# A change to a kernel

A Trainium2 kernel in raw Bass. Each change is traced through the code before it is run; then its result is given, and at the end why.

## The inputs

From the reference program:

~~~python
D_MODEL = 1024
BATCH = 1
SEQ = 512
DEPTH = 1
HEAD_DIM = 64
RMS_EPS = 1e-6
DSWA_PATTERNS = ((128, 1), (512, 4), (2048, 16))
DSWA_HEADS_PER_GROUP = 4
DSWA_HEADS = len(DSWA_PATTERNS) * DSWA_HEADS_PER_GROUP
DSWA_BLOCK = 128
A_WIDTH = DSWA_HEADS * HEAD_DIM
GLA_HEADS = 4
GLA_DK = D_MODEL // 2 // GLA_HEADS
GLA_DV = D_MODEL // GLA_HEADS
GLA_GATE_RANK = 16
GLA_TAU = 16.0
GLA_CHUNK = 64
DSA_HEADS = 12
IDX_HEADS = 8
IDX_DIM = 64
IDX_TOPK = 256
DSA_QBLOCK = 128
REL_BUCKETS = 32
REL_MAX_DIST = 2048
N_BIAS_HEADS = DSWA_HEADS + DSA_HEADS
D_FF = -(-8 * D_MODEL // (3 * 256)) * 256
PLE_DIM = 256
_IN_WIDTHS = (
    A_WIDTH, A_WIDTH, A_WIDTH,
    GLA_HEADS * GLA_DK, GLA_HEADS * GLA_DK,
    GLA_HEADS * GLA_DV, GLA_HEADS * GLA_DV, GLA_GATE_RANK,
    DSA_HEADS * HEAD_DIM, HEAD_DIM, HEAD_DIM,
    IDX_HEADS * IDX_DIM, IDX_DIM, IDX_HEADS,
)
N_IN = sum(_IN_WIDTHS)
kernel_name = "hybrid_dswa_gla_dsa_gated_block"
_drawn_inputs = setup_inputs
def setup_inputs(seed: int = 0) -> dict:
    key = jax.random.key(seed)
    ks = iter(jax.random.split(key, 32))
    def nrm(shape, scale):
        return jax.random.normal(next(ks), shape, jnp.float32) * scale
    def gain(shape):
        return 1.0 + nrm(shape, 0.05)
    D = D_MODEL
    return {
        "x": nrm((BATCH, SEQ, D), 1.0),
        "p": nrm((DEPTH, BATCH, SEQ, PLE_DIM), 1.0),
        "rel_bias": nrm((REL_BUCKETS, N_BIAS_HEADS), 0.2),
        "norm_mix": gain((DEPTH, D)),
        "w_in": nrm((DEPTH, D, N_IN), D ** -0.5),
        "qn_a": gain((DEPTH, HEAD_DIM)),
        "kn_a": gain((DEPTH, HEAD_DIM)),
        "qn_c": gain((DEPTH, HEAD_DIM)),
        "kn_c": gain((DEPTH, HEAD_DIM)),
        "w_alpha2": nrm((DEPTH, GLA_GATE_RANK, GLA_HEADS * GLA_DK), GLA_GATE_RANK ** -0.5),
        "b_alpha": nrm((DEPTH, GLA_HEADS * GLA_DK), 0.1),
        "gla_norm": gain((DEPTH, GLA_DV)),
        "w_out_a": nrm((DEPTH, DSWA_HEADS_PER_GROUP * HEAD_DIM, D), (DSWA_HEADS_PER_GROUP * HEAD_DIM) ** -0.5),
        "w_out_b": nrm((DEPTH, GLA_HEADS * GLA_DV, D), (GLA_HEADS * GLA_DV) ** -0.5),
        "w_out_c": nrm((DEPTH, DSA_HEADS * HEAD_DIM, D), (DSA_HEADS * HEAD_DIM) ** -0.5),
        "w_gate": nrm((DEPTH, D, 3 * D), D ** -0.5),
        "b_gate": nrm((DEPTH, 3 * D), 0.1),
        "w_o": nrm((DEPTH, D, D), D ** -0.5),
        "norm_ffn": gain((DEPTH, D)),
        "w_ffn_gate": nrm((DEPTH, D, D_FF), D ** -0.5),
        "w_ffn_up": nrm((DEPTH, D, D_FF), D ** -0.5),
        "w_ffn_down": nrm((DEPTH, D_FF, D), D_FF ** -0.5),
        "norm_ple": gain((DEPTH, D)),
        "w_ple_gate": nrm((DEPTH, D, D), D ** -0.5),
        "w_ple_proj": nrm((DEPTH, PLE_DIM, D), PLE_DIM ** -0.5),
    }
def setup_inputs(seed=0):
    import zlib
    import numpy as np
    out = dict(_drawn_inputs(seed))
    spreads = {}
    factors = {'qn_a': 8.0,
     'kn_a': 8.0,
     'qn_c': 8.0,
     'kn_c': 8.0,
     'b_alpha': 3.862,
     'gla_norm': 3.583,
     'b_gate': 4.271,
     'norm_ple': 22.812,
     'rel_bias': 4.822}
    for name, (base, spread) in spreads.items():
        noise = np.random.default_rng([zlib.crc32(name.encode()), seed]).standard_normal(out[name].shape)
        drawn = base * np.exp(spread * noise) if base else spread * noise
        out[name] = __import__('jax').numpy.asarray(drawn.astype(out[name].dtype))
    for name, factor in factors.items():
        out[name] = (out[name] * factor).astype(out[name].dtype)
    return out
~~~

## The kernel

This version passes the check below. Parts that the changes do not touch are left out, as marked.

~~~python
from contextlib import ExitStack
import numpy as np
import concourse.bass as bass
from concourse import mybir
F32 = mybir.dt.float32
F32R = mybir.dt.float32r
ALU = mybir.AluOpType
ACT = mybir.ActivationFunctionType
P = 128
S = 512
D = 1024
KD = D // P
NT = S // P
HD = 64
# ... lines 15 to 19 left out
GH, GV, CH = 4, 256, 64
NCH = S // CH
TAU = 16.0
FF = 2816
KF = FF // P
PLE = 256
CW = 256
# ... lines 27 to 35 left out
def shape_tables():
# ... lines 37 to 49 left out
    ident = (p == f).astype(np.float32)
# ... lines 51 to 53 left out
    return onehot, mask, np.concatenate([ident, head_ones, hidden, chunk_causal, np.ones((P, P), np.float32)], 1)
def build(nc, t, out):
    ctx = ExitStack()
    with ctx:
        base = (nc.sbuf_base + 63) // 64 * 64
        place = [base]
        def sb(name, shape, dt, at=None):
            size = int(np.prod(shape[1:])) * 4
# ... lines 62 to 64 left out
            return nc.alloc_sbuf_tensor_at(name, shape, dt, offset=at)
        TB = 4 * S
# ... lines 67 to 69 left out
        hT = sb("hT", [P, KD, S], F32)
        u_hi = sb("u_hi", [P, KD, S], F32R)
        u_lo = sb("u_lo", [P, KD, S], F32R)
        region = place[0]
        s_hi = sb("s_hi", [P, KF, S], F32R)
        s_lo = sb("s_lo", [P, KF, S], F32R)
        place[0] += 10 * TB
        tables = sb("tables", [P, 5 * P], F32)
        ident, head_ones, hidden = (tables[:, i * P:(i + 1) * P] for i in range(3))
        chunk_causal, ones = tables[:, 3 * P:4 * P], tables[:, 4 * P:5 * P]
        vec = sb("vec", [P, 58], F32)
        gains, bg = vec[:, 0:24].rearrange("p (n k) -> p n k", n=3), vec[:, 24:48]
# ... lines 82 to 87 stand in the diff
        assert place[0] <= nc.sbuf_usable_end, (place[0], nc.sbuf_usable_end)
        def tile(name, i, n=1, shape=None):
            return nc.alloc_sbuf_tensor_at(name, shape or [P, int(n * S)], F32, offset=region + i * TB)
        x_in_sb = [tile(f"x_in_sb{t_}", 24 + 2 * t_, 2) for t_ in range(NT)]
        onehot_sb, mask_sb, rv_sb = tile("onehot_sb", 8, 2), tile("mask_sb", 10, 2), tile("rv_sb", 50, 2)
        relb_sb, vec_rows = tile("relb_sb", 12), tile("vec_rows", 13)
        sq = [tile("sq0", 44), tile("sq1", 45)]
        sq_sum, rstd = tile("sq_sum", 46), tile("rstd", 47)
        normed = [tile("normed0", 48), tile("normed1", 49)]
        qa = [tile(f"qa{i}", 2 + i) for i in range(6)]
        ka = [tile(f"ka{i}", 24 + i) for i in range(6)]
        va = tile("va", 44, 6, [P, NT, 768])
# ... lines 100 to 102 left out
        cv = nc.alloc_sbuf_tensor_at("cv", [P, NT, HD], F32, offset=region + 37 * TB + TB // 2)
# ... lines 104 to 106 left out
        bv = [tile(f"bv{i}", (24, 26, 28, 6)[i], 2) for i in range(NT)]
# ... lines 108 to 113 left out
        score = [None, tile("score1", 2), tile("score2", 3), tile("score3", 4)]
        relu = [tile("relu0", 52), tile("relu1", 53)]
        g_t = [tile(f"g_t{i}", (2, 3, 4, 5, 20, 21)[i]) for i in range(6)]
        g_state = [tile(f"g_state{i}", 16 + i, 1, [P, 2, GV]) for i in range(4)]
        g_reset = tile("g_reset", 9)
        part = [tile(f"part{d}", 38 + d if d < 6 else 46 + d) for d in range(KD)]
        gate_t = [tile("gate_t0", 8), tile("gate_t1", 30)]
# ... lines 121 to 133 stand in the diff
            u_hi_done u_lo_done hi_ready lo_ready w_used proj_done head_raw head_sq head_ss head_rstd head_normed
# ... lines 135 to 141 stand in the diff
        raw_in = [ctx.enter_context(nc.semaphore(f"raw_in{i}")) for i in range(2)]
        proj_free = [ctx.enter_context(nc.semaphore(f"proj_free{i}")) for i in range(4)]
        qk_free = [ctx.enter_context(nc.semaphore(f"qk_free{i}")) for i in range(2)]
        x_in = [ctx.enter_context(nc.semaphore(f"x_in{i}")) for i in range(NT)]
        bias_a_in = [ctx.enter_context(nc.semaphore(f"bias_a_in{i}")) for i in range(2)]
        bias_c_in = [ctx.enter_context(nc.semaphore(f"bias_c_in{i}")) for i in range(4)]
# ... lines 148 to 152 left out
        slots, groups, g_of = [], [], {}
# ... lines 154 to 156 left out
        def group(key, n, kind, x=None, c0=0, m=P, kc=KD, toks=None, nc_=None):
            g_of[key] = len(groups)
            groups.append(dict(slot=n, kind=kind, x=x, c0=c0, m=m, kc=kc, toks=toks, n=nc_))
        def u_tile(k):
            return u_hi[:, k, :], u_lo[:, k, :]
        def o_tile(i):
            return s_hi[:, i, :], s_lo[:, i, :]
# ... lines 164 to 177 left out
        n_ = slot(KD, 88, [(0, cols(w_in, O_AL, 16)), (16, cols(w_in, O_CV, HD)), (80, cols(w_in, O_IW, 8))])
# ... lines 179 to 181 left out
        n_ = slot(KD, CW, [(HD * i, cols(w_in, (O_CK, O_CK, O_IK, O_IK)[i], HD)) for i in range(4)])
# ... lines 183 to 192 left out
        n_ = slot(2, D, [(0, rows("w_out_a"))])
# ... lines 194 to 196 left out
        for j_ in range(4):
            for key, w, kc, x in (("gc", w_gate, KD, u_tile), ("yc", w_oc, 6, lambda k: o_tile(10 + k))):
                n_ = slot(kc, CW, [(0, cols(w, (2 * D if key == "gc" else 0) + CW * j_))])
# ... lines 200 to 203 left out
        for j_ in range(4):
            for key, w, x in (("gb", w_gate, u_tile), ("yb", w_ob, lambda k: o_tile(2 + k))):
                n_ = slot(KD, CW, [(0, cols(w, (D if key == "gb" else 0) + CW * j_))])
# ... lines 207 to 209 left out
        PRE_SLOTS, PRE_GROUPS = len(slots), len(groups)
# ... lines 211 to 213 left out
        uses, bank_of, use_of = [0] * 4, [], []
        for g, gr in enumerate(groups):
            b_ = g % 2 if g < T4_GROUPS else g % 4
# ... lines 217 to 228 left out
        FFN_N, DOWN_N = PRE_SLOTS, PRE_SLOTS + 2 * (FF // CW)
        DOWN_ROWS = ((0, 6), (6, 6), (12, 5), (17, 5))
        PLE_N = DOWN_N + 4 * (D // CW)
        FFN_G, DOWN_G = PRE_GROUPS, PRE_GROUPS + 4 * (FF // CW)
        PLE_G = DOWN_G + 2 * (D // CW)
        FI, DI = FF // CW, D // CW
# ... lines 235 to 245 left out
                eng.wait_ge(sem["proj_done"], last_group[n] + 1)
# ... lines 247 to 339 left out
        def _(pool):
            def lo(n, kc, width, i2=0):
                pool.wait_ge(sem["hi_ready"], i2 + (n + 1))
                r = slice(0, kc * width)
                pool.tensor_tensor(w_lo[n % 2][:, r], w_raw[n % 2][:, r], w_hi[n % 2][:, r].bitcast(F32),
                                   ALU.subtract).then_inc(sem["lo_ready"], 1)
# ... lines 346 to 354 left out
            for j in range(5):
                lo(PLE_N + j, *((2, D) if j == 0 else (KD, CW)))
        @block.scalar
        def _(act):
            own = [0]
            def link(ins):
                own[0] += 1
                ins.then_inc(sem["act_step"], 1)
                act.wait_ge(sem["act_step"], own[0])
            def hi(n, kc=None, width=None, i_landed=0):
                if kc is None:
                    kc, width = slots[n][:2]
                act.wait_ge(raw_in[n % 2], landed_value(n) + i_landed)
                r = slice(0, kc * width)
                act.copy(w_hi[n % 2][:, r], w_raw[n % 2][:, r]).then_inc(sem["hi_ready"], 1)
            def next_hi(g):
                n = groups[g]["slot"]
                if first_group[n] == g:
                    if n + 1 < PRE_SLOTS:
                        wait_slot_used(act, n - 1)
                        hi(n + 1)
                    else:
                        wait_slot_used(act, n - 1)
                        hi(FFN_N, KD, CW)
            def dma(dst, src, s=None):
                act.dma_start(dst, src).then_inc(sem["const_in"] if s is None else s, 16)
# ... lines 381 to 385 left out
            for i, name in enumerate(("norm_mix", "norm_ffn", "norm_ple")):
                dma(vec_rows[8 * i:8 * i + 8, 0:P], t[name][0].rearrange("(k p) -> k p", p=P))
            for i, name in enumerate(("qn_a", "kn_a", "qn_c", "kn_c")):
                for half in range(2):
                    dma(vec_rows[54 + i:55 + i, HD * half:HD * half + HD], t[name])
            dma(vec_rows[24:48, 0:P], t["b_gate"][0].rearrange("(k p) -> k p", p=P))
# ... lines 392 to 407 stand in the diff
            norm(0)
            hi(0)
            def load_bias(dst, head, s):
                src = t["c_scratch"]
                act.dma_start(dst[:, :], bass.AP(tensor=src.tensor, offset=head * RV, ap=[[1, P], [1, S]])).then_inc(s, 16)
            act.wait_ge(sem["rv_done"], 2)
# ... lines 414 to 420 left out
            def head_norm(g):
                if g - 1 in chain_at:
                    c = chain_at[g - 1]
                    act.wait_ge(sem["head_ss"], c + 1)
                    link(act.activation(head_tmp[:, :], bank[MISC][:, :], ACT.Ln, scale=1.0 / HD, bias=st[:, 40:41]))
                    act.activation(head_tmp[:, :], head_tmp[:, :], ACT.Exp, scale=-0.5).then_inc(sem["head_rstd"], 1)
                if g in chain_at:
                    c = chain_at[g]
                    act.wait_ge(proj_free[bank_of[g]], use_of[g] + 1)
                    if c:
                        act.wait_ge(sem["head_normed"], c)
                    act.activation(head_tmp[:, :], chains[c][1][:, :], ACT.Square).then_inc(sem["head_sq"], 1)
            def take_bank(g, dst, src=None):
                act.wait_ge(sem["proj_done"], g + 1)
                act.copy(dst, bank[bank_of[g]][:, :] if src is None else src).then_inc(proj_free[bank_of[g]], 1)
            def tok_view(g, w=CW):
                return bank[bank_of[g]][:, 0:2 * w].rearrange("p (t c) -> p t c", t=2)
            for g in range(T1_GROUPS):
                next_hi(g)
# ... lines 440 to 443 left out
            def exp(u):
                U = units[u]
# ... lines 446 to 448 left out
            def take_probs(u):
                U = units[u]
# ... lines 451 to 482 left out
                    act.wait_ge(sem["proj_done"], g + 1)
# ... lines 484 to 513 left out
            def gla(h, stage):
# ... lines 515 to 535 left out
                elif stage == 3:
                    for e in range(2):
                        act.wait_ge(sem["gl_o"], 2 * h + e + 1)
                        act.copy(g_t[4 + e][:, :], bank[(OUT, MISC)[e]][:, :]).then_inc(sem["gl_osq"], 1)
                        act.wait_ge(sem["gl_osq"], 4 * h + 2 * e + 1)
                        act.activation(g_t[e][:, :], g_t[4 + e][:, :], ACT.Square).then_inc(sem["gl_osq"], 1)
                elif stage == 4:
                    act.wait_ge(sem["gl_ss"], h + 1)
                    link(act.activation(g_t[2][:, :], bank[2][:, :], ACT.Ln, scale=1.0 / GV, bias=st[:, 40:41]))
                    act.activation(g_t[2][:, :], g_t[2][:, :], ACT.Exp, scale=-0.5).then_inc(sem["gl_r"], 1)
            def gate_exp(g):
# ... lines 547 to 549 left out
                dst, bias = {"ga": lambda: (part[d], bg[:, d:d + 1]),
# ... lines 551 to 559 left out
                if key == "gb" and d >= 4:
                    act.wait_ge(sem["m_lo"], d - 3)
                act.wait_ge(sem["proj_done"], g + 1)
                act.activation(dst[:, :], bank[bank_of[g]][:, :], ACT.Exp, scale=-1.0, bias=bias).then_inc(
                    sem["r_done"] if key == "br" else proj_free[bank_of[g]], 1)
            act.wait_ge(sem["pv_done"], 64)
            act.wait_ge(sem["o_lo_done"], 8)
            for j in range(STEPS):
                gla(j // 5, j % 5)
                for g in t4_step[j]:
                    next_hi(g)
                    gate_exp(g)
            for g in range(T4_GROUPS, g_of["wo", 0]):
                next_hi(g)
                if kind_of[g][0] == "gb" and kind_of[g][1] == 0:
                    act.wait_ge(sem["r_prod"], KD)
                    act.copy(s_hi[:, 2 + KD - 1, :], silu_r[(KD - 1) % 4][:, :]).then_inc(sem["r_hi"], 1)
                gate_exp(g)
                key, d = kind_of[g]
                if key == "br" and d >= 1:
                    act.wait_ge(sem["r_prod"], d)
                    act.copy(s_hi[:, 2 + d - 1, :], silu_r[(d - 1) % 4][:, :]).then_inc(sem["r_hi"], 1)
# ... lines 582 to 598 stand in the diff
                else:
                    hi(FFN_N, KD, CW, (i + 1) * 16)
# ... lines 601 to 610 stand in the diff
                    else:
# ... lines 612 to 634 stand in the diff
                    hi(PLE_N + 2 + j, KD, CW)
                for c in range(2):
                    q = 2 * j + c
# ... lines 638 to 645 stand in the diff
            def link(ins):
                own[0] += 1
                ins.then_inc(sem["dve_step"], 1)
                dve.wait_ge(sem["dve_step"], own[0])
            dve.memset(st[:, 40:41], EPS)
            dve.memset(st[:, 41:42], 1.0).then_inc(sem["small_done"], 1)
            def norm_sum(j, d):
                dve.wait_ge(sem["sq_done"], KD * j + d + 1)
                if d == 0:
                    ins = dve.tensor_copy(sq_sum[:, :], sq[0][:, :])
                else:
                    dve.wait_ge(sem["sum_done"], KD * j + d)
                    ins = dve.tensor_tensor(sq_sum[:, :], sq_sum[:, :], sq[d % 2][:, :], ALU.add)
                ins.then_inc(sem["sum_done"], 1)
            def norm_scale(j):
                dve.wait_ge(sem["rstd_done"], j + 1)
                def lo(d):
                    dve.wait_ge(sem["u_hi_done"], KD * j + d + 1)
                    dve.tensor_tensor(u_lo[:, d, :], normed[d % 2][:, :], u_hi[:, d, :].bitcast(F32),
                                      ALU.subtract).then_inc(sem["u_lo_done"], 1)
                for d in range(KD):
                    if d >= 2:
                        lo(d - 2)
                        dve.wait_ge(sem["u_lo_done"], KD * j + d - 1)
                    dve.scalar_tensor_tensor(normed[d % 2][:, :], hT[:, d, :], gains[:, j, d:d + 1], rstd[:, :],
                                             ALU.mult, ALU.mult).then_inc(sem["normed_done"], 1)
                lo(KD - 2)
                lo(KD - 1)
            for d in range(KD):
                dve.wait_ge(sem["xt_done"], d + 1)
                dve.tensor_copy(hT[:, d, :], bank[QK[d % 2]][:, :]).then_inc(sem["h2_done"], 1)
                if d >= 1:
                    norm_sum(0, d - 1)
            norm_sum(0, KD - 1)
            dve.wait_ge(sem["const_in"], CONSTS)
            dve.wait_ge(sem["rv_mm"], 2)
            dve.tensor_tensor(rv_sb[0:24, 0:S], bank[TR[0]][0:24, :], mask_sb[0:24, 0:S], ALU.add).then_inc(
                sem["rv_done"], 1)
            dve.tensor_tensor(rv_sb[0:24, S:RV], bank[TR[1]][0:24, 0:P], mask_sb[0:24, S:RV], ALU.add).then_inc(
# ... lines 685 to 689 left out
            dve.tensor_scalar(bg, bg, -1.0, None, ALU.mult).then_inc(sem["vec_done"], 1)
            dve.wait_ge(sem["vec_done"], 1)
            norm_scale(0)
            def head_raw(g):
                if g in chain_at:
                    dve.wait_ge(sem["proj_done"], g + 1)
                    dve.tensor_copy(chains[chain_at[g]][1][:, :], bank[bank_of[g]][:, :]).then_inc(
                        proj_free[bank_of[g]], 1)
                if g - 1 in chain_at:
                    c = chain_at[g - 1]
                    dst = chains[c][1]
# ... lines 701 to 705 left out
            def scores(u):
                U = units[u]
# ... lines 708 to 717 left out
                for g, sub in enumerate(U["subs"]):
                    k, w = U["qk0"] + g, sub["k1"] - sub["k0"]
                    first = P * (U["b"] + 1) - 1 - sub["k0"]
# ... lines 721 to 723 left out
                    if u >= 16 and U["b"] > 0:
                        dve.tensor_tensor(seg, bank[QK[k % 2]][:, 0:w], table, ALU.add).then_inc(qk_free[k % 2], 1)
                        dve.wait_ge(qk_free[k % 2], k // 2 + 1)
                        ins = dve.tensor_tensor_reduce(seg, seg, score[U["b"]][:, 0:w], -1.0, 3.0e38, ALU.add,
                                                       ALU.min, st_(u, 3))
                        ins.then_inc(sem["s_ready"], 1)
                    elif u >= 16:
                        ins = dve.tensor_tensor_reduce(seg, bank[QK[k % 2]][:, 0:w], table, -1.0, 3.0e38, ALU.add,
                                                       ALU.min, st_(u, 3))
                        ins.then_inc(qk_free[k % 2], 1)
                    else:
                        ins = dve.tensor_tensor_reduce(seg, bank[QK[k % 2]][:, 0:w], table, -1.0, 3.0e38, ALU.add,
# ... lines 736 to 742 left out
            def normalise(u):
                U = units[u]
                dve.wait_ge(sem["exp_done"], u + 1)
                link(dve.reciprocal(st_(u, 5), st_(u, 4)))
                dve.tensor_scalar(U["S"][:, 0:U["width"]], U["S"][:, 0:U["width"]], st_(u, 5), None,
                                  ALU.mult).then_inc(sem["p_ready"], 1)
# ... lines 749 to 764 left out
                        dve.wait_ge(sem["proj_done"], g + 1)
# ... lines 766 to 768 left out
                        dve.wait_ge(sem["proj_done"], g + 1)
# ... lines 770 to 822 left out
            def gla(h, stage):
                if stage == 0:
# ... lines 825 to 832 left out
                    last = cum[:, CH - 1:S:CH]
# ... lines 834 to 852 left out
                elif stage == 2:
                    dve.wait_ge(sem["gl_e"], 4 * h + 4)
                    for c in range(NCH - 1):
                        dst = g_state[c // 2][:, c % 2, :]
                        src = bank[TR[c % 2]][:, 0:GV]
                        dve.wait_ge(sem["gl_u"], (NCH - 1) * h + c + 1)
                        if c == 0:
                            ins = dve.tensor_copy(dst, src)
                        else:
                            ins = dve.scalar_tensor_tensor(dst, g_state[(c - 1) // 2][:, (c - 1) % 2, :],
# ... lines 863 to 870 left out
            def gate(g):
                key, d = kind_of[g]
                b_ = bank_of[g]
                if key in ("ga", "gc", "gb"):
                    dst = {"ga": lambda: part[d], "gc": lambda: gate_t[d % 2], "gb": lambda: gate_b_t[d % 4]}[key]()
# ... lines 876 to 878 left out
                elif key == "ya":
                    dve.wait_ge(sem["proj_done"], g + 1)
                    dve.tensor_tensor(part[d][:, :], part[d][:, :], bank[b_][:, :], ALU.mult).then_inc(
                        proj_free[b_], 1)
                    dve.wait_ge(proj_free[b_], use_of[g] + 1)
                elif key == "yc":
                    dve.wait_ge(sem["proj_done"], g + 1)
                    dve.tensor_tensor(gate_t[d % 2][:, :], gate_t[d % 2][:, :], bank[b_][:, :], ALU.mult).then_inc(
                        proj_free[b_], 1)
                    dve.wait_ge(proj_free[b_], use_of[g] + 1)
                    dve.tensor_tensor(part[d][:, :], part[d][:, :], gate_t[d % 2][:, :], ALU.add).then_inc(
                        sem["part_done"], 1)
                elif key == "br":
                    tmp = silu_r[d % 4]
                    dve.wait_ge(sem["r_done"], d + 1)
                    link(dve.tensor_scalar(tmp[:, :], tmp[:, :], 1.0, None, ALU.add))
                    link(dve.reciprocal(tmp[:, :], tmp[:, :]))
                    dve.tensor_tensor(tmp[:, :], tmp[:, :], bank[b_][:, :], ALU.mult).then_inc(proj_free[b_], 1)
                    dve.wait_ge(proj_free[b_], use_of[g] + 1)
                    dve.tensor_tensor(tmp[:, :], tmp[:, :], bqk[d][:, :], ALU.mult).then_inc(sem["r_prod"], 1)
                elif key == "yb":
                    tmp = gate_b_t[d % 4]
                    dve.wait_ge(sem["proj_done"], g + 1)
                    dve.tensor_tensor(tmp[:, :], tmp[:, :], bank[b_][:, :], ALU.mult).then_inc(proj_free[b_], 1)
                    dve.wait_ge(proj_free[b_], use_of[g] + 1)
                    dve.tensor_tensor(tmp[:, :], tmp[:, :], part[d][:, :], ALU.add).then_inc(sem["m_sum"], 1)
# ... lines 905 to 908 left out
            def r_lo(d):
                dve.wait_ge(sem["r_hi"], d + 1)
                dve.tensor_tensor(s_lo[:, 2 + d, :], silu_r[d % 4][:, :], s_hi[:, 2 + d, :].bitcast(F32),
                                  ALU.subtract).then_inc(sem["r_lo"], 1)
            def m_lo(d):
                dve.wait_ge(sem["m_hi"], d + 1)
                dve.tensor_tensor(merged[d][1], gate_b_t[d % 4][:, :], merged[d][0].bitcast(F32),
                                  ALU.subtract).then_inc(sem["m_lo"], 1)
            for g in range(T4_GROUPS, g_of["wo", 0]):
# ... lines 918 to 921 left out
                if key == "br" and d >= 1:
                    r_lo(d - 1)
                if key == "yb":
                    m_lo(d)
            for d in range(KD):
                g = g_of["wo", d]
# ... lines 928 to 938 stand in the diff
                    dve.wait_ge(sem["ff_hi"], i * 2 + (c + 1))
                    dve.tensor_tensor(s_lo[:, bass.ds(i * 2 + c, 1), :], prod[c][:, :, :],
                                      s_hi[:, bass.ds(i * 2 + c, 1), :].bitcast(F32),
# ... lines 942 to 948 stand in the diff
                    lo(c)
# ... lines 950 to 967 stand in the diff
                    dve.wait_ge(proj_free[q % 4], ple_free(8 + q) + 1)
                    sg = sig[q % 2]
                    for i in range(2):
                        ins = dve.tensor_tensor(sg[:, i, :], sg[:, i, :], pp[2 * c + i][:, CW * j:CW * j + CW],
                                                ALU.mult)
                    link(ins)
                    dve.wait_ge(sem["ht_done"], q + 1)
                    dve.tensor_tensor(out_sb[q][:, :, :], sg[:, :, :],
                                      bank[TR[q % 2]][:, :].rearrange("p (t c) -> p t c", t=2),
                                      ALU.add).then_inc(sem["out_ready"], 1)
        @block.tensor
        def _(pe):
            def mm3(dst, w, x, start, stop):
                (wh, wl), (xh, xl) = w, x
                pe.matmul(dst, wh, xh, start=start, stop=False)
                pe.matmul(dst, wh, xl, start=False, stop=False)
                return pe.matmul(dst, wl, xh, start=False, stop=stop)
            def project(g):
                G = groups[g]
                n, b_ = G["slot"], bank_of[g]
                kc, width, _ = slots[n]
                wh, wl = part_views(n, kc, width)
                if first_group[n] == g:
                    pe.wait_ge(sem["lo_ready"], n + 1)
                if use_of[g]:
                    pe.wait_ge(proj_free[b_], use_of[g])
                if kind_of[g][0] == "wo" and kind_of[g][1] >= 4:
                    pe.wait_ge(sem["h2_done"], KD + kind_of[g][1] - 3)
                if G["kind"] == "feat":
                    c = slice(G["c0"], G["c0"] + G["m"])
                    for k in range(kc):
                        last = mm3(bank[b_][0:G["m"], :], (wh[:, k, c], wl[:, k, c]), G["x"](k), k == 0, k == kc - 1)
                else:
                    w = G["n"]
                    c = slice(G["c0"], G["c0"] + w)
                    for i, tb in enumerate(G["toks"]):
                        r = slice(P * tb, P * tb + P)
                        for k in range(kc):
                            last = mm3(bank[b_][:, w * i:w * i + w], (u_hi[:, k, r], u_lo[:, k, r]),
                                       (wh[:, k, c], wl[:, k, c]), k == 0, k == kc - 1)
                last.then_inc(sem["proj_done"], 1)
            def norm_total(j):
                pe.wait_ge(sem["sum_done"], KD * (j + 1))
                pe.matmul(bank[MISC][:, :], ones, sq_sum[:, :], start=True, stop=True).then_inc(sem["ss_done"], 1)
# ... lines 1012 to 1016 left out
            for d in range(KD):
                if d >= 2:
                    pe.wait_ge(sem["h2_done"], d - 1)
                for tb in range(NT):
                    if d == 0:
                        pe.wait_ge(x_in[tb], 16)
                    last = pe.transpose(bank[QK[d % 2]][:, P * tb:P * tb + P], x_in_sb[tb][:, P * d:P * d + P], ident)
                last.then_inc(sem["xt_done"], 1)
            norm_total(0)
            pe.wait_ge(sem["u_lo_done"], KD)
# ... lines 1027 to 1035 left out
            def qk(u):
                U = units[u]
# ... lines 1038 to 1044 left out
            def turn(u):
                U = units[u]
                pe.wait_ge(sem["p_ready"], u + 1)
                for c, ch in enumerate(U["chunks"]):
# ... lines 1049 to 1051 left out
                    for i, (at, _) in enumerate(ch):
                        last = pe.transpose(bank[TR[k % 2]][:, P * i:P * i + P], U["S"][:, at:at + P], ident)
                    last.then_inc(sem["t_done"], 1)
            def values(u):
                U = units[u]
# ... lines 1057 to 1102 left out
            def gla(h, stage):
# ... lines 1104 to 1109 left out
                elif stage == 1:
                    pe.wait_ge(sem["gl_qk"], 3 * h + 3)
                    for tb in range(NT):
                        last = pe.transpose(bank[2][:, P * tb:P * tb + P], bqk[2 * h + 1][:, P * tb:P * tb + P], ident)
                    last.then_inc(sem["gl_tk"], 1)
                    for tb in range(NT):
                        r = slice(P * tb, P * tb + P)
                        last = pe.matmul(bank[3][:, r], g_t[5][:, r], bqk[2 * h][:, r], start=True, stop=True)
                    last.then_inc(sem["gl_att"], 1)
                elif stage == 2:
                    pe.wait_ge(sem["gl_kend"], h + 1)
                    for c in range(NCH - 1):
# ... lines 1122 to 1125 left out
                        pe.matmul(bank[TR[c % 2]][:, 0:GV], g_t[1][r, P * (c // 2):P * (c // 2) + P],
                                  bv[c // 2][r, GV * h:GV * h + GV], start=True, stop=True).then_inc(sem["gl_u"], 1)
                elif stage == 3:
                    pe.wait_ge(sem["gl_attT"], h + 1)
                    pe.wait_ge(sem["gl_state"], (NCH - 1) * (h + 1))
                    for e in range(2):
                        b_ = bank[(OUT, MISC)[e]]
                        if h:
                            pe.wait_ge(sem["gl_osq"], 4 * (h - 1) + 2 * e + 1)
                        for tb in range(NT):
                            r = slice(P * tb, P * tb + P)
                            last = pe.matmul(b_[:, r], bv[tb][:, GV * h + P * e:GV * h + P * e + P], g_t[3][:, r],
                                             start=True, stop=False)
                            for c in (2 * tb, 2 * tb + 1):
                                if c:
                                    q = slice(CH * c, CH * c + CH)
                                    last = pe.matmul(b_[:, q], g_state[(c - 1) // 2][:, (c - 1) % 2, P * e:P * e + P],
                                                     bqk[2 * h][:, q], start=False, stop=(c % 2 == 1))
                        last.then_inc(sem["gl_o"], 1)
                else:
                    for e in range(2):
                        pe.wait_ge(sem["gl_osq"], 4 * h + 2 * e + 2)
                        last = pe.matmul(bank[2][:, :], ones, g_t[e][:, :], start=(e == 0), stop=(e == 1))
                    last.then_inc(sem["gl_ss"], 1)
            for j in range(STEPS):
                gla(j // 5, j % 5)
                for g in t4_step[j]:
                    project(g)
            for g in range(T4_GROUPS, PRE_GROUPS):
                key, d = kind_of[g]
                if key == "yb" and d == 0:
                    pe.wait_ge(sem["r_lo"], KD)
# ... lines 1158 to 1166 stand in the diff
                    pe.wait_ge(sem["lo_ready"], i * 2 + (n + 1))
                    for c in range(2):
# ... lines 1169 to 1181 stand in the diff
                    pe.wait_ge(sem["lo_ready"], i * 4 + (n + 1))
                    for c in range(2):
# ... lines 1184 to 1214 stand in the diff
                pe.wait_ge(sem["lo_ready"], PLE_N + 2 + j)
                for c in range(2):
                    q = 2 * j + c
                    pe.wait_ge(proj_free[q % 4], ple_free(8 + q))
                    for i in range(2):
                        r = slice(P * (2 * c + i), P * (2 * c + i) + P)
                        for k in range(KD):
                            last = mm3(bank[q % 4][:, CW * i:CW * i + CW], (u_hi[:, k, r], u_lo[:, k, r]),
                                       (wh[:, k, :], wl[:, k, :]), k == 0, k == KD - 1)
                    last.then_inc(sem["proj_done"], 1)
                    if q >= 2:
                        pe.wait_ge(sem["out_ready"], q - 1)
                    for i in range(2):
                        r = slice(P * (2 * c + i), P * (2 * c + i) + P)
                        for dd in range(2):
                            last = pe.transpose(bank[TR[q % 2]][:, CW * i + P * dd:CW * i + P * dd + P],
                                                hT[:, 2 * j + dd, r], ident)
                    last.then_inc(sem["ht_done"], 1)
# ... lines 1233 to 1235 left out
def kernel(**inputs):
# ... lines 1237 to 1244 left out
    out = nc.dram_tensor("out", (1, S, D), F32, kind="ExternalOutput").ap()
# ... lines 1246 to 1248 left out
~~~

## The check

Each version is built for the chip and then run in the instruction-level simulator with its race detector on. The run must end, and the outputs must be finite and agree with the reference within bounds. A version can fail by a data race, a semaphore race, a deadlock, NaN or inf, wrong values, a read of memory that it has not written, or a refusal by the build. The simulator fills memory that was never written with NaN and refuses most reads of bytes that still belong to an earlier tile.

## Change 1, to the kernel above

~~~diff
--- before.py
+++ after.py
@@ -82,6 +82,7 @@
         ba, gg, head_gains = vec[:, 48:52], vec[:, 52:54], vec[:, 54:58]
         iw = sb("iw", [P, NT, 8], F32)
         st = sb("st", [P, 64], F32)
+        token_root = st[:, 44:48]
         top8 = sb("top8", [P, 3, 8], F32)
         wa2_sb = sb("wa2_sb", [P, P], F32)
         decay = sb("decay", [P, NCH], F32)
@@ -121,13 +122,16 @@
         silu_r = [tile(f"silu_r{i}", 16 + i) for i in range(4)]
         gate_b_t = [tile(f"gate_b_t{i}", 44 + i) for i in range(4)]
         silu_g = [tile("silu_g0", 44), tile("silu_g1", 45)]
-        prod = [tile("prod0", 46, 1, [P, 1, S]), tile("prod1", 47, 1, [P, 1, S])]
+        prod = [tile("prod0", 46, 1, [P, 1, S]), tile("prod1", 48, 1, [P, 1, S])]
+        sq_row = [tile(f"sq_row{c}", 44 + c, 1, [P, 1, S]) for c in range(2)]
+        normed_row = [tile(f"normed_row{c}", 48 + c, 1, [P, 1, S]) for c in range(2)]
         p_sb = tile("p_sb", 50, 2, [P, NT, PLE])
+        p_hi, p_lo = (nc.alloc_sbuf_tensor_at(n_, [P, 2, S], F32R, offset=region + i * TB)
+                      for n_, i in (("p_hi_sb", 50), ("p_lo_sb", 52)))
         pp = [tile(f"pp{t_}", 2 + 2 * t_, 2) for t_ in range(NT)]
         sig = [tile("sig0", 12, 1, [P, 2, CW]), tile("sig1", 13, 1, [P, 2, CW])]
         out_sb = [tile(f"out_sb{i}", 14 + i, 1, [P, 2, CW]) for i in range(8)]
-        merged = [((s_hi[:, 16 + d, :], s_lo[:, 16 + d, :]) if d < 6 else (u_hi[:, d, :], u_lo[:, d, :]))
-                  for d in range(KD)]
+        merged = [(s_hi[:, i, :], s_lo[:, i, :]) for i in (10, 11, 12, 13, 14, 15, 0, 1)]
         bank = [ctx.enter_context(nc.psum_tensor(f"bank{i}", [P, S], F32)) for i in range(8)]
         QK, TR, OUT, MISC = (2, 3), (4, 5), 6, 7
         names = """const_in x_in_all bias_vec_out xt_done xt_free sq_done sum_done ss_done rstd_done normed_done
@@ -135,7 +139,7 @@
             rv_mm rv_done qk_done s_ready exp_done p_ready t_done t_free pv_done o_hi_done o_lo_done relu_done
             relu_used sel_done v_done b_done gl_L gl_abs gl_min gl_ln gl_scan gl_e gl_qk gl_tk gl_kend gl_att
             gl_attT gl_u gl_state gl_o gl_osq gl_ss gl_r gl_out e_done sig_ready part_done r_done r_prod r_hi r_lo
-            m_sum m_hi m_lo h2_done ff_silu ff_prod ff_hi ff_lo h3_done p_in pt_done p_hi p_lo pp_done
+            m_sum m_hi m_lo h2_done ff_silu ff_scaled ff_hi ff_lo h3_done p_in pt_done p_hi p_lo pp_done
             ple_sig ple_mul ht_done out_ready out_done dve_step act_step hg_in hg_done small_done index_in
             reset_done scratch_done wa2_in vec_turned vec_done""".split()
         sem = {n: ctx.enter_context(nc.semaphore(n)) for n in names}
@@ -392,16 +396,18 @@
             dma(vec_rows[48:52, 0:P], t["b_alpha"][0].rearrange("(k p) -> k p", p=P))
             dma(wa2_sb[0:16, :], t["w_alpha2"][0, :, 0:P], sem["wa2_in"])
             dma(vec_rows[52:54, 0:P], t["gla_norm"][0].rearrange("(k p) -> k p", p=P))
+            def root(j, dst, total):
+                act.wait_ge(sem["ss_done"], j + 1)
+                link(act.activation(dst, total, ACT.Ln, scale=1.0 / D, bias=st[:, 40:41]))
+                act.activation(dst, dst, ACT.Exp, scale=-0.5).then_inc(sem["rstd_done"], 1)
             def norm(j):
                 for d in range(KD):
                     if d >= 2:
                         act.wait_ge(sem["sum_done"], KD * j + d - 1)
                     act.wait_ge(sem["h2_done"], KD * j + d + 1)
                     act.activation(sq[d % 2][:, :], hT[:, d, :], ACT.Square).then_inc(sem["sq_done"], 1)
-                act.wait_ge(sem["ss_done"], j + 1)
                 act.wait_ge(sem["small_done"], 1)
-                link(act.activation(rstd[:, :], bank[MISC][:, :], ACT.Ln, scale=1.0 / D, bias=st[:, 40:41]))
-                act.activation(rstd[:, :], rstd[:, :], ACT.Exp, scale=-0.5).then_inc(sem["rstd_done"], 1)
+                root(j, rstd[:, :], bank[MISC][:, :])
                 for d in range(KD):
                     act.wait_ge(sem["normed_done"], KD * j + d + 1)
                     act.copy(u_hi[:, d, :], normed[d % 2][:, :]).then_inc(sem["u_hi_done"], 1)
@@ -582,17 +588,25 @@
                 if key == "yb":
                     act.wait_ge(sem["m_sum"], d + 1)
                     act.copy(merged[d][0], gate_b_t[d % 4][:, :]).then_inc(sem["m_hi"], 1)
-            for g in range(g_of["wo", 0], PRE_GROUPS):
-                next_hi(g)
             dma(p_sb[:, :, :], t["p"][0, 0].rearrange("(t p) c -> p t c", p=P), sem["p_in"])
-            norm(1)
-            def ffn(i, last=False):
-                act.wait_ge(sem["proj_done"], i * 4 + FFN_G)
-                hi(FFN_N + 1, KD, CW, i * 16)
-                for c in range(2):
-                    act.wait_ge(sem["proj_done"], i * 4 + (FFN_G + c + 1))
-                    act.wait_ge(proj_free[2 + c], i + uses[2 + c])
-                    act.activation(silu_g[c][:, :], bank[c][:, :], ACT.Silu).then_inc(proj_free[c], 1)
+            for d in range(KD):
+                next_hi(g_of["wo", d])
+                act.wait_ge(sem["normed_done"], KD + d + 1)
+                act.copy(u_hi[:, d, :], normed[d % 2][:, :]).then_inc(sem["u_hi_done"], 1)
+                if d == KD - 1:
+                    act.wait_ge(sem["proj_done"], FFN_G)
+                    hi(FFN_N + 1, KD, CW)
+                if d >= 2:
+                    act.wait_ge(sem["sum_done"], KD + d - 1)
+                act.activation(sq[d % 2][:, :], hT[:, d, :], ACT.Square).then_inc(sem["sq_done"], 1)
+            root(1, rstd[:, :], bank[MISC][:, :])
+            def ffn(i, first=False, last=False):
+                if not first:
+                    act.wait_ge(sem["proj_done"], i * 4 + FFN_G)
+                    hi(FFN_N + 1, KD, CW, i * 16)
+                for c in range(2):
+                    act.wait_ge(proj_free[c], i + (uses[c] + 1))
+                    act.activation(silu_g[c][:, :], silu_g[c][:, :], ACT.Silu).then_inc(sem["ff_silu"], 1)
                 act.wait_ge(sem["proj_done"], i * 4 + (FFN_G + 2))
                 if last:
                     hi(DOWN_N, DOWN_ROWS[0][1], CW)
@@ -601,10 +615,22 @@
                 for c in range(2):
                     act.wait_ge(proj_free[2 + c], i + (uses[2 + c] + 1))
                     act.copy(s_hi[:, bass.ds(i * 2 + c, 1), :], prod[c][:, :, :]).then_inc(sem["ff_hi"], 1)
-            with act.Fori(0, FI - 1) as i:
+            ffn(0, first=True)
+            with act.Fori(1, FI - 1) as i:
                 ffn(i)
             ffn(FI - 1, last=True)
-            def down(i, last=False):
+            for k in range(2):
+                act.wait_ge(sem["pt_done"], 2)
+                act.copy(p_hi[:, k, :], bank[TR[k]][:, :]).then_inc(sem["p_hi"], 1)
+            def rows_hi(i):
+                for c in range(2):
+                    act.wait_ge(sem["normed_done"], i * 2 + (2 * KD + c + 1))
+                    act.copy(u_hi[:, bass.ds(i * 2 + c, 1), :], normed_row[c][:, :, :]).then_inc(
+                        sem["u_hi_done"], 1)
+                    act.wait_ge(sem["sum_done"], i * 2 + (2 * KD + c - 1))
+                    act.activation(sq_row[c][:, :, :], hT[:, bass.ds(i * 2 + c, 1), :], ACT.Square).then_inc(
+                        sem["sq_done"], 1)
+            def down(i, first=False, last=False):
                 for c in range(4):
                     if c == 0:
                         act.wait_ge(sem["proj_done"], i * 2 + DOWN_G)
@@ -612,23 +638,24 @@
                         act.wait_ge(sem["w_used"], i * 3 + c)
                     if c < 3:
                         hi(DOWN_N + c + 1, DOWN_ROWS[c + 1][1], CW, i * 32)
+                        if c == 1 and not first:
+                            rows_hi(i - 1)
                     elif last:
                         hi(PLE_N, 2, D)
                     else:
                         hi(DOWN_N, DOWN_ROWS[0][1], CW, (i + 1) * 32)
-            with act.Fori(0, DI - 1) as i:
+            down(0, first=True)
+            with act.Fori(1, DI - 1) as i:
                 down(i)
             down(DI - 1, last=True)
-            for k in range(2):
-                act.wait_ge(sem["pt_done"], k + 1)
-                act.copy(s_hi[:, k, :], bank[TR[k]][:, :]).then_inc(sem["p_hi"], 1)
+            rows_hi(DI - 1)
             act.wait_ge(sem["proj_done"], PLE_G)
             hi(PLE_N + 1, KD, CW)
             for g in range(8):
                 tb, c = g // 2, g % 2
                 act.wait_ge(sem["proj_done"], PLE_G + g + 1)
                 act.copy(pp[tb][:, S * c:S * c + S], bank[g % 4][:, :]).then_inc(proj_free[g % 4], 1)
-            norm(2)
+            root(2, token_root, bank[MISC][:, 0:NT])
             for j in range(4):
                 if j < 3:
                     act.wait_ge(sem["proj_done"], PLE_G + 8 + 2 * j)
@@ -638,8 +665,10 @@
                     act.wait_ge(sem["proj_done"], PLE_G + 8 + q + 1)
                     if q >= 2:
                         act.wait_ge(sem["out_ready"], q - 1)
-                    act.activation(sig[q % 2][:, :, :], bank[q % 4][:, :].rearrange("p (t c) -> p t c", t=2),
-                                   ACT.Sigmoid).then_inc(proj_free[q % 4], 1)
+                    for i in range(2):
+                        ins = act.activation(sig[q % 2][:, i, :], bank[q % 4][:, CW * i:CW * i + CW], ACT.Sigmoid,
+                                             scale=token_root[:, 2 * c + i:2 * c + i + 1])
+                    ins.then_inc(proj_free[q % 4], 1)
         @block.vector
         def _(dve):
             own = [0]
@@ -928,11 +957,28 @@
                 dve.wait_ge(sem["proj_done"], g + 1)
                 dve.tensor_tensor(hT[:, d, :], hT[:, d, :], bank[bank_of[g]][:, :], ALU.add).then_inc(
                     sem["h2_done"], 1)
+                dve.wait_ge(sem["h2_done"], KD + d + 1)
+                if d >= 2:
+                    dve.wait_ge(sem["u_lo_done"], KD + d - 1)
+                dve.tensor_scalar(normed[d % 2][:, :], hT[:, d, :], gains[:, 1, d:d + 1], None,
+                                  ALU.mult).then_inc(sem["normed_done"], 1)
                 if d:
                     norm_sum(1, d - 1)
+                dve.wait_ge(sem["u_hi_done"], KD + d + 1)
+                dve.tensor_tensor(u_lo[:, d, :], normed[d % 2][:, :], u_hi[:, d, :].bitcast(F32),
+                                  ALU.subtract).then_inc(sem["u_lo_done"], 1)
             norm_sum(1, KD - 1)
-            norm_scale(1)
+            dve.wait_ge(sem["rstd_done"], 2)
             def ffn(i, first=False):
+                for c in range(2):
+                    dve.wait_ge(sem["proj_done"], i * 4 + (FFN_G + 1 + c))
+                    if not first:
+                        dve.wait_ge(proj_free[2 + c], i + uses[2 + c])
+                    dve.tensor_tensor(silu_g[c][:, :], bank[c][:, :], rstd[:, :], ALU.mult).then_inc(proj_free[c], 1)
+                for c in range(2):
+                    dve.wait_ge(sem["ff_silu"], i * 2 + (c + 1))
+                    dve.tensor_tensor(silu_g[c][:, :], silu_g[c][:, :], rstd[:, :], ALU.mult).then_inc(
+                        sem["ff_scaled"], 1)
                 if not first:
                     dve.wait_ge(sem["ff_lo"], i * 2)
                 def lo(c):
@@ -942,7 +988,7 @@
                                       ALU.subtract).then_inc(sem["ff_lo"], 1)
                 for c in range(2):
                     dve.wait_ge(sem["proj_done"], i * 4 + (FFN_G + 3 + c))
-                    dve.wait_ge(proj_free[c], i + (uses[c] + 1))
+                    dve.wait_ge(sem["ff_scaled"], i * 2 + (c + 1))
                     dve.tensor_tensor(prod[c][:, 0, :], silu_g[c][:, :], bank[2 + c][:, :], ALU.mult).then_inc(
                         proj_free[2 + c], 1)
                 for c in range(2):
@@ -950,18 +996,31 @@
             ffn(0, first=True)
             with dve.Fori(1, FI) as i:
                 ffn(i)
+            for k in range(2):
+                dve.wait_ge(sem["p_hi"], k + 1)
+                dve.tensor_tensor(p_lo[:, k, :], bank[TR[k]][:, :], p_hi[:, k, :].bitcast(F32),
+                                  ALU.subtract).then_inc(sem["p_lo"], 1)
+            dve.wait_ge(sem["ff_lo"], KF)
+            link(dve.memset(sq_sum[:, :], 0.0))
             with dve.Fori(0, DI) as i:
                 for c in range(2):
                     dve.wait_ge(sem["proj_done"], i * 2 + (DOWN_G + c + 1))
                     row = hT[:, bass.ds(i * 2 + c, 1), :]
                     dve.tensor_tensor(row, row, bank[c][:, :].unsqueeze(1), ALU.add).then_inc(sem["h2_done"], 1)
-            for k in range(2):
-                dve.wait_ge(sem["p_hi"], k + 1)
-                dve.tensor_tensor(s_lo[:, k, :], bank[TR[k]][:, :], s_hi[:, k, :].bitcast(F32),
-                                  ALU.subtract).then_inc(sem["p_lo"], 1)
-            for d in range(KD):
-                norm_sum(2, d)
-            norm_scale(2)
+                    dve.wait_ge(sem["h2_done"], i * 2 + (2 * KD + c + 1))
+                    dve.wait_ge(sem["u_lo_done"], i * 2 + (2 * KD + c - 1))
+                    dve.tensor_tensor(normed_row[c][:, :, :], row,
+                                      gains[:, 2, bass.ds(i * 2 + c, 1)].unsqueeze(2).to_broadcast([P, 1, S]),
+                                      ALU.mult).then_inc(sem["normed_done"], 1)
+                for c in range(2):
+                    dve.wait_ge(sem["u_hi_done"], i * 2 + (2 * KD + c + 1))
+                    dve.tensor_tensor(u_lo[:, bass.ds(i * 2 + c, 1), :], normed_row[c][:, :, :],
+                                      u_hi[:, bass.ds(i * 2 + c, 1), :].bitcast(F32),
+                                      ALU.subtract).then_inc(sem["u_lo_done"], 1)
+                    dve.wait_ge(sem["sq_done"], i * 2 + (2 * KD + c + 1))
+                    dve.wait_ge(sem["sum_done"], i * 2 + (2 * KD + c))
+                    dve.tensor_tensor(sq_sum[:, :], sq_sum[:, :], sq[c][:, :], ALU.add).then_inc(
+                        sem["sum_done"], 1)
             for j in range(4):
                 for c in range(2):
                     q = 2 * j + c
@@ -1158,9 +1217,7 @@
                 if key == "wo" and d == 0:
                     pe.wait_ge(sem["m_lo"], KD)
                 project(g)
-            norm_total(1)
-            pe.wait_ge(sem["u_lo_done"], 2 * KD)
-            with pe.Fori(0, FI) as i:
+            def ffn(i, first=False):
                 for half in range(2):
                     n = FFN_N + half
                     wh, wl = part_views(n, KD, CW)
@@ -1169,13 +1226,24 @@
                         b_ = 2 * half + c
                         pe.wait_ge(proj_free[b_], i + uses[b_])
                         for k in range(KD):
+                            if first and half == 0 and c == 0:
+                                pe.wait_ge(sem["u_lo_done"], KD + k + 1)
                             last = mm3(bank[b_][:, :], (wh[:, k, P * c:P * c + P], wl[:, k, P * c:P * c + P]),
                                        u_tile(k), k == 0, k == KD - 1)
                         last.then_inc(sem["proj_done"], 1)
-            pe.wait_ge(sem["ff_lo"], KF)
+                        if first and half == 0 and c == 0:
+                            norm_total(1)
+            ffn(0, first=True)
+            with pe.Fori(1, FI) as i:
+                ffn(i)
+            pe.wait_ge(sem["p_in"], 16)
+            for k in range(2):
+                for tb in range(NT):
+                    last = pe.transpose(bank[TR[k]][:, P * tb:P * tb + P], p_sb[:, tb, P * k:P * k + P], ident)
+                last.then_inc(sem["pt_done"], 1)
             for b_ in range(4):
                 pe.wait_ge(proj_free[b_], uses[b_] + FI)
-            with pe.Fori(0, DI) as i:
+            def down(i, first=False):
                 for j, (k0, kc) in enumerate(DOWN_ROWS):
                     n = DOWN_N + j
                     wh, wl = part_views(n, kc, CW)
@@ -1184,31 +1252,35 @@
                         if j == 0:
                             pe.wait_ge(sem["h2_done"], i * 2 + (2 * KD - 1 + c))
                         for k in range(kc):
+                            if first and c == 0:
+                                pe.wait_ge(sem["ff_lo"], k0 + k + 1)
                             last = mm3(bank[c][:, :], (wh[:, k, P * c:P * c + P], wl[:, k, P * c:P * c + P]),
                                        o_tile(k0 + k), j == 0 and k == 0, j == 3 and k == kc - 1)
                         if j == 3:
                             last.then_inc(sem["proj_done"], 1)
                     if j < 3:
                         last.then_inc(sem["w_used"], 1)
-            pe.wait_ge(sem["p_in"], 16)
-            for k in range(2):
-                for tb in range(NT):
-                    last = pe.transpose(bank[TR[k]][:, P * tb:P * tb + P], p_sb[:, tb, P * k:P * k + P], ident)
-                last.then_inc(sem["pt_done"], 1)
+            down(0, first=True)
+            with pe.Fori(1, DI) as i:
+                down(i)
             pe.wait_ge(sem["p_lo"], 2)
-            for b_ in range(2):
-                pe.wait_ge(sem["h2_done"], 3 * KD)
             wh, wl = part_views(PLE_N, 2, D)
             pe.wait_ge(sem["lo_ready"], PLE_N + 1)
             for g in range(8):
                 tb, c = g // 2, g % 2
                 r, q = slice(P * tb, P * tb + P), slice(S * c, S * c + S)
+                if g < 2:
+                    pe.wait_ge(sem["h2_done"], 3 * KD - 1 + g)
                 pe.wait_ge(proj_free[g % 4], ple_free(g))
                 for k in range(2):
-                    last = mm3(bank[g % 4][:, :], (s_hi[:, k, r], s_lo[:, k, r]), (wh[:, k, q], wl[:, k, q]),
+                    last = mm3(bank[g % 4][:, :], (p_hi[:, k, r], p_lo[:, k, r]), (wh[:, k, q], wl[:, k, q]),
                                k == 0, k == 1)
                 last.then_inc(sem["proj_done"], 1)
-            norm_total(2)
+            pe.wait_ge(sem["sum_done"], 3 * KD)
+            for tb in range(NT):
+                last = pe.matmul(bank[MISC][:, tb:tb + 1], sq_sum[:, P * tb:P * tb + P], ones[:, 0:1], start=True,
+                                 stop=True)
+            last.then_inc(sem["ss_done"], 1)
             pe.wait_ge(sem["u_lo_done"], 3 * KD)
             for j in range(4):
                 wh, wl = part_views(PLE_N + 1 + j, KD, CW)
~~~

### Trace

1. Diff hunks in order.
   - `token_root = st[:, 44:48]` is new.
   - `prod1` moves from tile 47 to 48. `sq_row` is 44/45, `normed_row` 48/49, `p_hi`/`p_lo` 50-51/52-53. `merged` moves to `s_hi`/`s_lo` rows 10..15, 0, 1.
   - Semaphore `ff_prod` becomes `ff_scaled`.
   - ACT gets `root(j, dst, total)`. Norm 1 is fused into the wo loop, and SiLU reads values already scaled in SBUF. `p_hi` copies move ahead of down, and `rows_hi` sits inside down. Sigmoid takes `scale=token_root[...]`.
   - DVE gets norm 1 in the wo loop, two rstd multiplies per FFN trip, and norm 2 in the down loop.
   - PE peels `ffn(0)` and `down(0)`, moves the p transposes ahead of down, and makes token sums in bank 7.

2. Space. The region is 22+22+10 = 54 tiles. `p_lo` at 52 with two tiles ends exactly at 54. `token_root` lies inside the 64 columns of `st`. Nothing grows.

3. `merged`. Does a write to `s_hi[10+d]` hit operands still being read? yc reads `o_tile(10 + k)`. ACT writes after `m_sum >= d+1`, which DVE raises after the proj_done of yb group d. PE matmuls complete in program order, per the Trainium skill's TensorE page, so the earlier yc reads are over. `u_hi` no longer holds merged rows, so writing `u_hi[d]` during wo disturbs no wo operand.

4. The wo loop at d=0, 1, 2, 7 (KD=8).
   - DVE adds into hT (h2_done 9), writes normed[0] (normed_done 9), and waits u_hi_done 9, which ACT's copy gives.
   - At d=2 normed[0] is reused after u_lo_done 9, and u_hi_done 9 was met at d=0.
   - ACT's square at d=2 waits sum_done 9, from `norm_sum(1, 0)`, which DVE runs in trip 1.
   - At d=7 ACT waits proj_done FFN_G, meaning the wo projections, whose own gate is h2_done 12. No cycle appears.

5. Bank 0 at the first FFN matmul. The removed `u_lo_done >= 2 * KD` covered every wo read; now k=0 waits only u_lo_done 9. Which wo reads are still ordered? PE waits lo_ready for FFN_N, which needs `hi(FFN_N)`, issued by ACT at the last slot's first group (d=6 at two groups per slot), after normed_done 14 of d=5. Reads for d=0..5 are therefore covered, and d=6, 7 are not. Whether bank 0 belongs to d=6 or 7 depends on PRE_GROUPS mod 4, and the group lists are left out. This stays open and the verdict does not rest on it. Banks 1, 2, 3 are written after all eight u_lo waits.

6. FFN, trips 0, 1 and 10.
   - `norm_total(1)` follows the first group, and DVE waits rstd_done 2. sum_done 16, ss_done 2 and rstd_done 2 form a chain that protects tiles 44, 45 and 46 before `silu_g` and `prod0` reuse them.
   - DVE raises proj_free[c] to uses+1, ACT waits uses+1 and raises ff_silu, and DVE raises ff_scaled before prod.
   - Trip 1 rewrites `silu_g` only after proj_free[2+c] = 1+uses. Trip 10 follows the same counts, reaching ff_silu 22. rstd (47) survives because `prod1` moved.

7. p tiles. `p_hi` overwrites `p_sb`, which PE transposes. ACT waits `pt_done >= 2`, so both sets of reads are complete. DVE waits p_hi 1 and 2 before reading banks 4 and 5.

8. Down, DI=4.
   - DVE trip 0 raises h2_done to 17 and 18 and normed_done to 17 and 18, then waits u_hi_done 17. ACT supplies that in `rows_hi(0)` inside `down(1)` after w_used 4, which needs PE's j=0, which needs h2_done 17 and 18. The circle does not close.
   - Row r=0 squares after sum_done 15, r=2 after 17, r=7 after 22, each covering row r-2.
   - The memset of `sq_sum` (the bytes of `prod0`) follows ff_lo 22 and is linked. Total sum_done is 24.
   - PE's per-k ff_lo waits run from 1 to 22 in order.

9. PLE banks. Group 0 waits h2_done 23 and group 1 waits 24, matching the last reads of banks 0 and 1. Token sums use `sq_sum` columns as lhsT against a column of ones, giving a [128,1] result per token block after sum_done 24.

10. `token_root`: who writes it, and what stands before its first read? ACT runs `root(2, token_root, ...)`: a linked Ln, then `act.activation(dst, dst, ACT.Exp, scale=-0.5).then_inc(sem["rstd_done"], 1)`. For j=0, q=0 ACT then waits proj_done PLE_G+8, runs `hi(PLE_N + 2)`, waits proj_done PLE_G+9, and issues Sigmoid with `scale=token_root[:, 0:1]`. ACT never waits `rstd_done >= 3`.

11. Can another wait carry that order? proj_done PLE_G+9 comes from PE after u_lo_done 24, lo_ready PLE_N+2 (from `hi(PLE_N + 1)`, issued before root(2)) and proj_free from the pp copies, also before root(2). None follows the Exp. The hi_ready from `hi(PLE_N + 2)` is raised after it, but feeds j=1, not j=0. For q=0 nothing orders the write with the read.

12. Does sharing an engine close it? The Trainium skill's VectorE page says that, with no semaphore between, a ScalarE accumulator output used as the next op's `scale` reads stale, and that one intervening DVE op removes the measured staleness. Here a large copy does intervene, so values would probably be right. That is timing, though, not a semaphore order. The kernel orders its own same-engine reads throughout: Ln to Exp by `link`, the g_t copy to Square by `wait_ge(sem["gl_osq"], ...)`. In norms 0 and 1 `rstd` was read on DVE, behind rstd_done.

13. Weighing. Counts, aliases and loops close, apart from bank 0 in step 5, which is possible and would also be a data race. The missing wait between Exp and Sigmoid on `token_root` holds on every schedule. The forecast is a data race report on `st` columns 44..47, between ACT's Exp and its first Sigmoid.

Verdict before the run: it fails with a data race (chance of passing: 13 in 100).

### Result

The version read memory that it had not written, or went out of bounds.

~~~text
RuntimeError: Attempt to read data for sbuf tensor sq0_76 (id: 33) accessed memory that's potentially conflicting with
  - sq_row0_178 (line 91, 
~~~

## Trying a fix

The message, cut after "line 91,", reports a read through `sq0_76` (id 33) of bytes held by `sq_row0_178`; line 91 belongs to the latter tensor. Both names cover tile 44. In the down phase `rows_hi` squares `hT` into `sq_row[c]` and raises `sq_done`. DVE waits for that count, 17 at i=0, c=0, then the added `dve.tensor_tensor(sq_sum[:, :], sq_sum[:, :], sq[c][:, :], ALU.add)` reads the older name. The count and address agree, but the owner does not; c=1 repeats this on tile 45. A repair must read through the writer's name, since `sq` has no dynamic-row shape for ACT's write. The other row buffers are read by their own names. Separately, step 10's unwaited `token_root` read is ordered by waiting for the third `rstd_done`.

~~~diff
--- before.py
+++ after.py
@@ -657,4 +657,5 @@
                 act.copy(pp[tb][:, S * c:S * c + S], bank[g % 4][:, :]).then_inc(proj_free[g % 4], 1)
             root(2, token_root, bank[MISC][:, 0:NT])
+            act.wait_ge(sem["rstd_done"], 3)
             for j in range(4):
                 if j < 3:
@@ -1020,5 +1021,5 @@
                     dve.wait_ge(sem["sq_done"], i * 2 + (2 * KD + c + 1))
                     dve.wait_ge(sem["sum_done"], i * 2 + (2 * KD + c))
-                    dve.tensor_tensor(sq_sum[:, :], sq_sum[:, :], sq[c][:, :], ALU.add).then_inc(
+                    dve.tensor_tensor(sq_sum[:, :], sq_sum[:, :], sq_row[c][:, 0, :], ALU.add).then_inc(
                         sem["sum_done"], 1)
             for j in range(4):
~~~

`sq_row[c][:, 0, :]` has the [P, S] shape and bytes of the old operand, now under the name ACT wrote, so both parities pass the ownership check. No space is added. The three `root` calls raise `rstd_done` to exactly 3, and ACT issues the third before its new wait, so no circle forms. The remaining risk is the bank 0 reuse left open in step 5, or another fault that this early stop hid. A pass is more likely than not. Chance of passing: 77 in 100.

The patched version passed the check.

The pass confirms that reading `sq_row[c][:, 0, :]` ends the name conflict; the patched version was not run on a chip. That hunk moves no byte and leaves the arithmetic and order as they were, so it satisfies the ownership rule alone. The `rstd_done` wait adds an order the code lacked, but no run tested it alone, so its need is not proven. The writer's name was not the only way: the kernel already gives a bank that row shape with `bank[c][:, :].unsqueeze(1)`, so ACT could by the same view have written `sq[c][:, :].unsqueeze(1)`, leaving the read as it was; that was not run. No part of the change is given up. Step 5's bank 0 is untouched.

## Why change 1 failed

The rule comes from the check: most reads of bytes that now belong to another tile are refused, DVE's read here among them, even where offset, shape and semaphore order all agree. Before the change, ACT's squares for norm 2 were written to `sq[d % 2]` and read by `norm_sum` under that same name. Here the bytes were already the intended squares, ordered by `sq_done`, so from the code a chip would read them rightly and only the checker objects.

The trace in hindsight. Step 8 fell short. It traced the down loop's semaphores and the bytes of `sq_sum`, but never compared the name that ACT writes with the name that DVE reads. Step 1 had listed `sq_row` at 44/45, and the declaration of `sq0` at 44 is printed, so asking who last wrote `sq[c]` under that name would have shown the fault.

Steps 10 to 13 found a real omission: ACT reads `token_root` as `scale` with no wait on the Exp that wrote it. The patched version adds that wait. Whether the checker would have reported its absence was not run. Step 12 cites a measured stale read of a ScalarE accumulator output used as `scale`; this is the output of an ordinary activation with other instructions between, so that measurement does not settle the chip here.

Step 13 is false where it says that aliases close: the `sq`/`sq_row` alias does not, and its down loop comes before the place that step 13 forecast. Step 1 miscounts the `rstd` multiplies: an FFN trip has two for each `c`, four in all. Step 5 left bank 0 open. The patched version does not touch that place, and its pass shows no fault there in the check.

To carry over. When a change gives a buffer a second name over the same bytes, list every writer and reader and check that each read uses the name of the latest write, even where semaphores and addresses agree.
